# A change to a kernel

A Trainium2 kernel in raw Bass. Each change is traced through the code before it is run; then its result is given, and at the end why.

## The inputs

From the reference program:

~~~python
D_MODEL = 1024
BATCH = 1
SEQ = 512
DEPTH = 2
HEAD_DIM = 64
BLOCK = 128
A_HEADS = 8
A_KV = 2
WINDOW = 128
B_HEADS = 8
B_KV = 2
GRID_W = 64
C_WIDTH = 512
C_GROUPS = 4
C_GROUP_DIM = C_WIDTH // C_GROUPS
CHUNK = 128
N_BRANCH = 3
BRANCH_WIDTH = 512
ROPE_THETA = 10000.0
MEM_LEN = 256
X_HEADS = 4
X_HEAD_DIM = 128
X_WIDTH = X_HEADS * X_HEAD_DIM
D_FF = 2816
CONV_W = 3
ALPHA = (2 * DEPTH) ** 0.25
BETA = (8 * DEPTH) ** -0.25
LN_EPS = 1e-5
RMS_EPS = 1e-6
A_Q_W = A_HEADS * HEAD_DIM
A_KV_W = A_KV * HEAD_DIM
B_Q_W = B_HEADS * HEAD_DIM
B_KV_W = B_KV * HEAD_DIM
IN_SIZES = (A_Q_W, A_KV_W, A_KV_W, B_Q_W, B_KV_W, B_KV_W, 2 * C_WIDTH, N_BRANCH * D_MODEL)
D_IN = sum(IN_SIZES)
EPS = 1e-6
D_FF_2 = 4 * D_MODEL
N_EVEN = (DEPTH + 1) // 2
N_ODD = DEPTH // 2
BLOCK_Q = 128
REL_BUCKETS = 32
REL_MAX_DIST = 128
N_BIAS_HEADS = 8
SSD_D_INNER = D_MODEL
SSD_HEAD_DIM = 64
SSD_HEADS = SSD_D_INNER // SSD_HEAD_DIM
SSD_GROUPS = 4
SSD_STATE = 128
SSD_CONV = 4
RET_HEADS = 4
def setup_inputs(seed=0):
    out = dict(first_inputs(seed))
    for name, value in second_inputs(seed + 1).items():
        if name != "x":
            out[name + "_2"] = value
    return out
def setup_inputs(seed=0):
    import zlib
    import numpy as np
    out = dict(_drawn_inputs(seed))
    spreads = {}
    factors = {'b_gate': 4.392,
     'a_sink': 24.671,
     'b_q_gain': 8.0,
     'b_k_gain': 8.0,
     'c_ln_g': 8.0,
     'c_ln_b': 8.0,
     'c_bs': 8.0,
     'f_conv_b': 4.881,
     'e_conv_b_2': 5.837,
     'e_D_2': 16.477,
     'o_sinks_2': 8.0}
    for name, (base, spread) in spreads.items():
        noise = np.random.default_rng([zlib.crc32(name.encode()), seed]).standard_normal(out[name].shape)
        drawn = base * np.exp(spread * noise) if base else spread * noise
        out[name] = jnp.asarray(drawn.astype(out[name].dtype))
    for name, factor in factors.items():
        out[name] = (out[name] * factor).astype(out[name].dtype)
    return out
~~~

## The kernel

This version passes the check below. Parts that the changes do not touch are left out, as marked.

~~~python
from contextlib import ExitStack
import math
import numpy as np
import concourse.bass as bass
from concourse import mybir
ALU = mybir.AluOpType
ACT = mybir.ActivationFunctionType
AX = mybir.AxisListType.X
F32 = mybir.dt.float32
F32R = mybir.dt.float32r
ds = bass.ds
P = 128
S = 512
D = 1024
KD = D // P
NB = S // P
DEPTH = 2
# ... lines 18 to 24 left out
NEG = -1.0e30
# ... lines 26 to 31 left out
CONSTS = ["ident", "ones", "mean", "pair", "rotA", "rotB", "rotC", "dup0", "dup1", "tri", "flip",
          "row0", "row1", "row2", "row3"]
def constants():
# ... lines 35 to 49 left out
    mats = np.stack([c[n] for n in CONSTS], 1).astype(np.float32)
# ... lines 51 to 58 left out
    ropes = []
# ... lines 60 to 62 left out
    ropes = np.stack(ropes, 1)
    band = np.zeros((P, 3 * P), np.float32)
    j = np.arange(3 * P)
    band[np.abs(i[:, None] - (j[None] - P)) > P] = NEG
    diag = np.where(i[None] >= i[:, None], 0.0, NEG).astype(np.float32)
# ... lines 68 to 80 left out
class Seen:
    def __init__(self, sems):
        self.count = {}
        self.step = {}
        for sem_name, step in sems:
            self.count[sem_name] = 0
            self.step[sem_name] = step
    def __call__(self, sem_name, times=1):
        self.count[sem_name] += self.step[sem_name] * times
        return self.count[sem_name]
def build(nc, a, out, bias_dram):
    ctx = ExitStack()
    with ctx:
# ... lines 94 to 98 left out
        X = sb("x_t", [P, KD, S])
        XH = sb("x_high", [P, KD, S], F32R)
        XL = sb("x_low", [P, KD, S], F32R)
        T = sb("tiles", [P, TT, S])
        R = sb("split_tiles", [P, RT, S], F32R)
        MAT = sb("mats", [P, len(CONSTS), P])
        M = {n: MAT[:, i, :] for i, n in enumerate(CONSTS)}
        mask = sb("mask", [P, 3 * P])
        diag = sb("diag", [P, P])
        zero = sb("zero", [P, 1])
        prm = sb("params", [P, 400])
        st = sb("stats", [P, 64])
        T2 = sb("work", [P, 8, S])
        scale_rows = sb("scales", [P, P])
        MD = sb("modulations", [P, 96])
        c_wide = sb("c_columns", [P, KD, 32])
        G = ctx.enter_context(nc.psum_tensor("gemm", [P, 2, S], F32))
        Q = ctx.enter_context(nc.psum_tensor("scores", [P, 4, S], F32))
# ... lines 117 to 123 stand in the diff
            sem[f"w_landed{i}"] = s_
        class Engine:
            def __init__(self, kind, eng, waits):
                self.kind, self.eng = kind, eng
                self.ticks = {n: 0 for n in names}
                self.landed = [0] * WRING
# ... lines 130 to 136 stand in the diff
                self.seen = Seen([(n, 16 if "landed" in n or n == "out_stored" else 1) for n in waits])
            def tick(self, name, by=1):
                self.ticks[name] += by
                return self.ticks[name]
        def pick(src, idx):
            return src[:, idx:idx + 1, :]
        def fetch(me, w, n, cols):
# ... lines 144 to 146 left out
            if me.sp:
                if me.raw_free[s] is not None:
                    me.sp.wait_ge(sem[me.raw_free[s][0]], me.raw_free[s][1])
                me.sp.dma_start(W32[:, s, 0:n].rearrange("p (k n) -> p k n", n=cols), w).then_inc(w_landed[s], 16)
            return s, me.landed[s]
        def unit(me, w, K, src, bank, cols=P, N=S, ready=None, begin=True, end=True):
            n = K * cols
            s, landed = fetch(me, w, n, cols)
# ... lines 155 to 159 left out
            if me.pool:
# ... lines 161 to 165 left out
                me.pool.tensor_tensor(WL[:, h, 0:n], W32[:, s, 0:n], WH[:, h, 0:n].bitcast(F32),
                                      ALU.subtract).then_inc(sem["w_split"], 1)
# ... lines 168 to 177 left out
                        me.pe.wait_ge(sem["dve_step"], ready[k])
# ... lines 179 to 183 left out
        def unit_pair(me, weights, K, src, ready):
            slots, made = [], []
            for w in weights:
# ... lines 187 to 194 left out
                if me.pool:
# ... lines 196 to 200 left out
                    me.pool.tensor_tensor(WL[:, h, 0:K * P], W32[:, s, 0:K * P], WH[:, h, 0:K * P].bitcast(F32),
                                          ALU.subtract).then_inc(sem["w_split"], 1)
# ... lines 203 to 209 left out
                    me.pe.wait_ge(sem["dve_step"], ready[k])
# ... lines 211 to 227 left out
        def gemm(me, w, K, count, src, evac, N=S):
# ... lines 229 to 234 left out
        def wcols(w, lead, k0, K, c0, cols=P):
# ... lines 236 to 241 left out
        def split_tiles(me, z, hi, lo):
            if me.kind == "dve":
                me.eng.sem_inc(sem["dve_to_act"], 1)
                me.eng.wait_ge(sem["act_to_dve"], me.seen("act_to_dve"))
                me.eng.tensor_tensor(lo, z, hi.bitcast(F32), ALU.subtract).then_inc(sem["dve_done"], 1)
                me.eng.wait_ge(sem["dve_done"], me.seen("dve_done"))
            if me.kind == "act":
                me.eng.wait_ge(sem["dve_to_act"], me.seen("dve_to_act"))
                me.eng.activation(hi, z, ACT.Copy).then_inc(sem["act_done"], 1)
                me.eng.wait_ge(sem["act_done"], me.seen("act_done"))
                me.eng.sem_inc(sem["act_to_dve"], 1)
        def mm(me, o, l, r, start=True, stop=True):
            return me.eng.matmul(o, l, r, start=start, stop=stop)
        def dve(me, name, *args, **kw):
            if me.kind == "dve":
                fn = {"tt": me.eng.tensor_tensor, "ts": me.eng.tensor_scalar, "stt": me.eng.scalar_tensor_tensor,
                      "cp": me.eng.tensor_copy, "rec": me.eng.reciprocal, "max": me.eng.reduce_max}[name]
                fn(*args, **kw).then_inc(sem["dve_done"], 1)
                me.dve.wait_ge(sem["dve_done"], me.seen("dve_done"))
# ... lines 261 to 268 left out
                me.dve.sem_inc(sem["dve_to_pe"], 1)
                me.dve.wait_ge(sem["pe_to_dve"], me.seen("pe_to_dve"))
            if me.pe:
                me.pe.wait_ge(sem["dve_to_pe"], me.seen("dve_to_pe"))
                calls().then_inc(sem["pe_to_dve"], 1)
        def rstd(me, src, dst, scale, eps):
            if me.dve:
                me.dve.tensor_scalar(dst, src, scale, eps, ALU.mult, ALU.add).then_inc(sem["dve_done"], 1)
                me.dve.wait_ge(sem["dve_done"], me.seen("dve_done"))
                me.dve.sem_inc(sem["dve_to_act"], 1)
                me.dve.wait_ge(sem["act_to_dve"], me.seen("act_to_dve"))
            if me.act:
                me.act.wait_ge(sem["dve_to_act"], me.seen("dve_to_act"))
                me.act.activation(dst, dst, ACT.Sqrt).then_inc(sem["act_done"], 1)
                me.act.wait_ge(sem["act_done"], me.seen("act_done"))
                me.act.sem_inc(sem["act_to_dve"], 1)
            if me.dve:
                me.dve.reciprocal(dst, dst).then_inc(sem["dve_done"], 1)
                me.dve.wait_ge(sem["dve_done"], me.seen("dve_done"))
        def norm(me, z, dst, g, b=None, sq=None, center=True, eps=1e-5, n=KD, ratio=1.0, parts=None):
# ... lines 289 to 292 left out
                    me.dve.tensor_scalar(T[:, 23, :], O[:, 0, :], ratio, None, ALU.mult).then_inc(sem["dve_done"], 1)
                    me.dve.wait_ge(sem["dve_done"], me.seen("dve_done"))
# ... lines 295 to 298 left out
                                             ALU.subtract).then_inc(sem["dve_done"], 1)
                        me.eng.wait_ge(sem["dve_done"], me.seen("dve_done"))
                    me.eng.sem_inc(sem["dve_to_act"], 1)
            if me.kind == "act":
                for k in range(n):
                    me.eng.wait_ge(sem["dve_to_act"], me.seen("dve_to_act"))
# ... lines 305 to 309 left out
                last.then_inc(sem["pe_to_dve"], 1)
            if me.kind == "dve":
                me.eng.wait_ge(sem["pe_to_dve"], me.seen("pe_to_dve"))
# ... lines 313 to 315 left out
                    me.eng.tensor_tensor(dst[:, k, :], z[:, k, :], T[:, 23, :], ALU.mult).then_inc(sem["dve_done"], 1)
                    me.eng.wait_ge(sem["dve_done"], me.seen("dve_done"))
                    if g is not None:
                        me.eng.sem_inc(sem["dve_to_act"], 1)
            if me.kind == "act" and g is not None:
                for k in range(n):
                    me.eng.wait_ge(sem["dve_to_act"], me.seen("dve_to_act"))
                    bias = 0.0 if b is None else b[:, k:k + 1]
                    me.eng.activation(dst[:, k, :], dst[:, k, :], ACT.Identity, bias=bias,
                                      scale=g[:, k:k + 1]).then_inc(sem["act_done"], 1)
                    me.eng.wait_ge(sem["act_done"], me.seen("act_done"))
                    if parts is not None:
                        me.eng.activation(parts[0][:, k, :], dst[:, k, :], ACT.Copy).then_inc(sem["act_done"], 1)
                        me.eng.wait_ge(sem["act_done"], me.seen("act_done"))
                    me.eng.sem_inc(sem["act_to_dve"], 1)
            if me.kind == "dve" and g is not None:
                for k in range(n):
                    me.eng.wait_ge(sem["act_to_dve"], me.seen("act_to_dve"))
                    if parts is not None:
                        me.eng.tensor_tensor(parts[1][:, k, :], dst[:, k, :], parts[0][:, k, :].bitcast(F32),
                                             ALU.subtract).then_inc(sem["dve_done"], 1)
                        me.eng.wait_ge(sem["dve_done"], me.seen("dve_done"))
# ... lines 338 to 340 left out
                    me.dve.sem_inc(sem["dve_to_pe"], 1)
                    me.dve.wait_ge(sem["pe_to_dve"], me.seen("pe_to_dve"))
                if me.pe:
                    me.pe.wait_ge(sem["dve_to_pe"], me.seen("dve_to_pe"))
                    mm(me, Q[:, 0, :], M[rot], t[:, k, :]).then_inc(sem["pe_to_dve"], 1)
                if me.dve:
                    me.dve.tensor_tensor(tmp, Q[:, 0, :], sin, ALU.mult).then_inc(sem["dve_done"], 1)
                    me.dve.wait_ge(sem["dve_done"], me.seen("dve_done"))
                    me.dve.tensor_tensor(t[:, k, :], t[:, k, :], cos, ALU.mult).then_inc(sem["dve_done"], 1)
                    me.dve.wait_ge(sem["dve_done"], me.seen("dve_done"))
                    me.dve.tensor_tensor(t[:, k, :], t[:, k, :], tmp, ALU.add).then_inc(sem["dve_done"], 1)
                    me.dve.wait_ge(sem["dve_done"], me.seen("dve_done"))
        def to_natural(me, src, dst, nb=NB):
# ... lines 354 to 358 left out
                me.dve.sem_inc(sem["dve_to_pe"], 1)
                me.dve.wait_ge(sem["pe_to_dve"], me.seen("pe_to_dve"))
            if me.pe:
                me.pe.wait_ge(sem["dve_to_pe"], me.seen("dve_to_pe"))
                calls().then_inc(sem["pe_to_dve"], 1)
            if me.dve:
                me.dve.tensor_copy(dst,
                                   Q[:, 0, 0:nb * P].rearrange('p (c f) -> p c f', c=nb)).then_inc(sem["dve_done"], 1)
                me.dve.wait_ge(sem["dve_done"], me.seen("dve_done"))
        def softmax(me, maps, nk, scale, bias, pm, sink=None, nmap=4):
# ... lines 369 to 374 left out
                                                ALU.add).then_inc(sem["dve_done"], 1)
                    me.dve.wait_ge(sem["dve_done"], me.seen("dve_done"))
            if me.kind == "dve":
                me.eng.reduce_max(mx, logits[:, 0:nmap, :], AX).then_inc(sem["dve_done"], 1)
                me.eng.wait_ge(sem["dve_done"], me.seen("dve_done"))
                if sink is not None:
                    me.eng.tensor_tensor(mx, mx, sink, ALU.max).then_inc(sem["dve_done"], 1)
                    me.eng.wait_ge(sem["dve_done"], me.seen("dve_done"))
                    me.eng.tensor_tensor(sk, sink, mx, ALU.subtract).then_inc(sem["dve_done"], 1)
                    me.eng.wait_ge(sem["dve_done"], me.seen("dve_done"))
                me.eng.tensor_scalar(mx, mx, -inner, None, ALU.mult).then_inc(sem["dve_done"], 1)
                me.eng.wait_ge(sem["dve_done"], me.seen("dve_done"))
# ... lines 387 to 391 left out
            if me.dve:
                me.dve.sem_inc(sem["dve_to_act"], 1)
                me.dve.wait_ge(sem["act_to_dve"], me.seen("act_to_dve"))
            if me.act:
                me.act.wait_ge(sem["dve_to_act"], me.seen("dve_to_act"))
                for args, kw in calls:
                    me.act.activation(*args, **kw).then_inc(sem["act_done"], 1)
                    me.act.wait_ge(sem["act_done"], me.seen("act_done"))
                me.act.sem_inc(sem["act_to_dve"], 1)
            if me.kind == "dve":
                if sink is not None:
                    me.eng.tensor_tensor(sm, sm, sk, ALU.add).then_inc(sem["dve_done"], 1)
                    me.eng.wait_ge(sem["dve_done"], me.seen("dve_done"))
                me.eng.reciprocal(sm, sm).then_inc(sem["dve_done"], 1)
# ... lines 406 to 424 left out
        def gqa(me, qt, kdup, vn, first, nk_of, bias_of, sink, dst_h, dst_l, blk, g, fill=None):
# ... lines 426 to 461 left out
            split_tiles(me, o, hi, lo)
        def load(me, *pairs):
            if me.kind == "dve":
                me.eng.sem_inc(sem["dve_to_sp"], 1)
                me.eng.wait_ge(sem["in_landed"], me.seen("in_landed", len(pairs)))
            if me.kind == "sp":
                me.eng.wait_ge(sem["dve_to_sp"], me.seen("dve_to_sp"))
                for dst, src in pairs:
                    with nc.allow_non_contiguous_dma(reason="small parameter columns"):
                        me.eng.dma_start(dst, src).then_inc(sem["in_landed"], 16)
# ... lines 472 to 476 left out
        def dup_keys(me, src, dst):
            def calls():
                for g in range(2):
                    last = mm(me, Q[:, g, :], M[f"dup{g}"], src)
# ... lines 481 to 485 left out
                me.pe.wait_ge(sem["dve_to_pe"], me.seen("dve_to_pe"))
                calls().then_inc(sem["pe_to_dve"], 1)
            if me.dve:
                me.dve.tensor_copy(dst, Q[:, 0:2, :]).then_inc(sem["dve_done"], 1)
                me.dve.wait_ge(sem["dve_done"], me.seen("dve_done"))
# ... lines 491 to 499 stand in the diff
        c_act = prm[:, 320:328]
        def mod_unit(me, l, i, free):
            which, piece, k = i // 24, i % 24 // KD, i % KD
            half = (i // KD) % 2
            s_, landed = fetch(me, a["mod_w_2"][l, which][k * P:(k + 1) * P, piece * D:(piece + 1) * D]
# ... lines 505 to 507 left out
            if me.pe:
# ... lines 509 to 511 left out
                for j in range(4):
                    last = mm(me, O[32 * j:32 * j + 32, half, 0:256], c_wide[:, k, :],
# ... lines 514 to 516 left out
        def mod_out(me, l, i, read):
            half, n = (i // KD) % 2, 48 * l + 8 * (i // KD)
            kept, turned, made = me.tick("dve_step"), me.tick("pe_step"), me.tick("dve_step")
# ... lines 520 to 522 left out
            if me.pe:
                me.pe.wait_ge(sem["dve_step"], kept)
                for h in range(2):
                    last = me.pe.transpose(Q[:, 0, h * P:(h + 1) * P], T[:, 2, h * P:(h + 1) * P], M["ident"])
                last.then_inc(sem["pe_step"], 1)
            if me.dve:
                me.dve.wait_ge(sem["pe_step"], turned)
# ... lines 530 to 534 left out
            return R[:, k % 12, :], R[:, 12 + k % 12, :]
        def conv_ffn(me, l):
            c = PRM[l]
            start = me.tick("dve_step")
            if me.dve:
                me.dve.wait_ge(sem["dve_step"], start - 1)
# ... lines 541 to 553 stand in the diff
                if i < 48:
                    read = mod_unit(me, l, i, mods["made"].get(i // KD - 2, start))
                    mods["read"] = read if i % KD == KD - 1 else None
                    mods["i"] += 1
            def convolved(q, half, done):
                b, acc = half, T2[:, 2 * (q % 2) + half, :]
                tile, o = q + half * (D_FF // P), G[:, half, :]
                kc = [c["conv_k"][:, tile + 44 * j:tile + 44 * j + 1] for j in range(3)]
                first = me.tick("act_step")
                if me.act:
# ... lines 564 to 566 left out
                    me.act.activation(acc, o, ACT.Identity, bias=c["f_conv_b"][:, tile:tile + 1],
                                      scale=kc[1]).then_inc(sem["act_step"], 1)
                left, right = me.tick("dve_step"), me.tick("dve_step")
                if me.dve:
                    me.dve.wait_ge(sem["act_step"], first)
                    me.dve.scalar_tensor_tensor(acc[:, 1:S], o[:, 0:S - 1], kc[0], acc[:, 1:S], ALU.mult,
                                                ALU.add).then_inc(sem["dve_step"], 1)
                    me.dve.wait_ge(sem["dve_step"], left)
                    me.dve.scalar_tensor_tensor(acc[:, 0:S - 1], o[:, 1:S], kc[2], acc[:, 0:S - 1], ALU.mult,
# ... lines 576 to 578 left out
            def gated(q, ready):
# ... lines 580 to 591 left out
                if me.act:
# ... lines 593 to 595 left out
                    me.act.activation(hi, h, ACT.Copy).then_inc(sem["act_step"], 1)
                low[q] = me.tick("dve_step")
                if me.dve:
                    me.dve.wait_ge(sem["act_step"], high[q])
                    me.dve.tensor_tensor(lo, h, hi.bitcast(F32), ALU.subtract).then_inc(sem["dve_step"], 1)
# ... lines 601 to 638 left out
        def mean_part(me, j, added):
# ... lines 640 to 643 left out
            if me.pe:
                me.pe.wait_ge(sem["dve_step"], added)
                if j == KD - 1:
                    mm(me, O[:, 0, :], M["mean"], X[:, j, :], False, True).then_inc(sem["pe_step"], 1)
        def centred_norm(me, g, b, fills):
# ... lines 649 to 652 left out
            for j in range(KD):
                moved.append(me.tick("dve_step"))
                if me.dve:
                    me.dve.tensor_tensor(X[:, j, :], X[:, j, :], O[:, 0, :], ALU.subtract).then_inc(sem["dve_step"], 1)
            fills[0]()
            for j in range(KD):
                squared = me.tick("act_step")
                if me.act:
                    me.act.wait_ge(sem["dve_step"], moved[j])
                    me.act.activation(sq[j], X[:, j, :], ACT.Square).then_inc(sem["act_step"], 1)
# ... lines 663 to 727 left out
        def memory_turn(me, k):
            hi, lo = mem_tile(k)
            bank = k % 4
            flipped, high = me.tick("pe_step"), me.tick("act_step")
# ... lines 732 to 739 left out
            if me.act:
                me.act.wait_ge(sem["pe_step"], flipped)
                me.act.activation(hi, Q[:, bank, 0:MEM], ACT.Copy).then_inc(sem["act_step"], 1)
            me.memory_low[k] = me.tick("dve_step")
            if me.dve:
                me.dve.wait_ge(sem["act_step"], high)
                me.dve.tensor_tensor(lo, Q[:, bank, 0:MEM], hi.bitcast(F32), ALU.subtract).then_inc(sem["dve_step"], 1)
        def cross(me, l):
# ... lines 748 to 752 left out
            def keys(first, last):
                for j in range(first, last):
# ... lines 755 to 757 left out
                    if me.act:
                        me.act.wait_ge(sem["unit_done"], done)
                        me.act.activation((Kx if j < 4 else Vr)[:, j % 4 // 2, j % 2 * MEM:j % 2 * MEM + MEM],
                                          G[:, j % 2, 0:MEM], ACT.Copy).then_inc(sem["act_step"], 1)
# ... lines 762 to 765 left out
            for j in range(4):
                done = first_two[j] if j < 2 else unit(me, wcols(a["x_wq"], l, 0, KD, j * P), KD, xs, j % 2)
                kept_q[j] = me.tick("act_step")
                if me.act:
                    me.act.wait_ge(sem["unit_done"], done)
                    me.act.activation(Qx[:, j, :], G[:, j % 2, :], ACT.Copy).then_inc(sem["act_step"], 1)
                me.bank_freed[j % 2] = ("act_step", kept_q[j])
                if j == 2:
                    for h in range(4):
                        flipped = me.tick("pe_step")
# ... lines 776 to 783 left out
                        if me.act:
                            me.act.wait_ge(sem["pe_step"], flipped)
                            me.act.activation(Vn[:, h, :, :], Q[:, h, 0:MEM].rearrange("p (b f) -> p b f", b=2),
                                              ACT.Copy).then_inc(sem["act_step"], 1)
            scored, made_exp, scaled, turned, kept, split = {}, {}, {}, {}, {}, {}
            def scores(i):
                pr, blk = i // 4, i % 4
                scored[i] = me.tick("pe_step")
                if me.pe:
                    me.pe.wait_ge(sem["act_step"], max(kept_q[3], v_made[3], kept.get(i - 4, 0)))
# ... lines 794 to 825 left out
            def turn_over(i):
# ... lines 827 to 834 left out
                if me.act:
                    me.act.wait_ge(sem["pe_step"], turned[i])
                    me.act.activation(T2[:, 4 + i % 4, :], Q[:, i % 4, :], ACT.Copy).then_inc(sem["act_step"], 1)
            def values(i):
                pr, blk = i // 4, i % 4
                o = O[:, i % 2, 0:2 * P].rearrange("p (m q) -> p m q", m=2)
                valued, high = me.tick("pe_step"), me.tick("act_step")
                hi = R[:, 4 + 2 * pr:6 + 2 * pr, blk * P:(blk + 1) * P]
                lo = R[:, 16 + 2 * pr:18 + 2 * pr, blk * P:(blk + 1) * P]
                if me.pe:
                    me.pe.wait_ge(sem["act_step"], kept[i])
# ... lines 846 to 852 left out
                if me.act:
                    me.act.wait_ge(sem["pe_step"], valued)
                    me.act.activation(hi, o, ACT.Copy).then_inc(sem["act_step"], 1)
                split[i] = me.tick("dve_step")
                if me.dve:
                    me.dve.wait_ge(sem["act_step"], high)
                    me.dve.tensor_tensor(lo, o, hi.bitcast(F32), ALU.subtract).then_inc(sem["dve_step"], 1)
# ... lines 860 to 869 left out
            for j in range(KD):
# ... lines 871 to 873 left out
                if me.dve:
                    me.dve.wait_ge(sem["unit_done"], done)
                    me.dve.wait_ge(sem["act_step"], me.x_done)
                    me.dve.scalar_tensor_tensor(X[:, j, :], X[:, j, :], ALPHA, G[:, j % 2, :], ALU.mult,
                                                ALU.add).then_inc(sem["dve_step"], 1)
# ... lines 879 to 910 stand in the diff
            Aq, Ak, Av = T[:, 0:4, :], T[:, 4:6, :], T[:, 6, :].rearrange("p (c f) -> p c f", c=NB)
            Bq, Bk, Bv = T[:, 9:13, :], T[:, 13:15, :], T[:, 15, :].rearrange("p (c f) -> p c f", c=NB)
            cosA, sinA, cosB, sinB = T[:, 7, :], T[:, 8, :], T[:, 20, :], T[:, 21, :]
            V, U = T[:, 16:20, :], T[:, 9:13, :]
            mg = T[:, 16:24, :]
            vn = T2[:, 4:8, :].rearrange("p g (c f) -> p g c f", c=NB)
            wsT, wsr, cbs = T[:, 13, :], T[:, 14, :], T[:, 15, :]
# ... lines 918 to 924 stand in the diff
                me.pe.wait_ge(sem["dve_step"], fresh)
            if me.act:
                me.act.wait_ge(sem["dve_step"], fresh)
            def gelu_unit(n, dst, bank, done=None):
                done = done or unit(me, zi(n), KD, xs, bank)
# ... lines 930 to 935 left out
            def rope_in(bank, done, dst, cos, sin, tmp, gain, after):
                turned, kept = me.tick("dve_step"), me.tick("dve_step")
                if me.dve:
                    me.dve.wait_ge(sem["unit_done"], done)
                    if after is not None:
                        me.dve.wait_ge(sem["pe_step"], after)
                    if gain is None:
# ... lines 943 to 949 left out
                me.bank_freed[bank] = ("dve_step", kept)
                return turned, kept
            def rope_turn(rot, parts, dst, tmp, free, copied=None):
                turned, kept = parts
                ready = me.tick("pe_step")
                if me.pe:
                    me.pe.wait_ge(sem["dve_step"], max(turned, free))
                    if copied is not None:
                        me.pe.wait_ge(sem["act_step"], copied)
                    mm(me, O[:, 1, :], M[rot], tmp).then_inc(sem["pe_step"], 1)
                made = me.tick("dve_step")
                if me.dve:
                    me.dve.wait_ge(sem["dve_step"], kept)
# ... lines 963 to 989 left out
            for j in range(4):
                moved = me.tick("dve_step")
                if me.dve:
                    me.dve.tensor_tensor(V[:, j, :], V[:, j, :], T[:, 22, :],
                                         ALU.subtract).then_inc(sem["dve_step"], 1)
# ... lines 995 to 1001 left out
            if me.pe:
                me.pe.wait_ge(sem["tables"], me.tables_in[l])
# ... lines 1004 to 1006 left out
            if me.act:
                me.act.wait_ge(sem["pe_step"], w_turned)
                me.act.activation(wsT, Q[:, 0, :], ACT.Copy).then_inc(sem["act_step"], 1)
# ... lines 1010 to 1033 left out
            for j in range(4):
# ... lines 1035 to 1038 left out
                if me.act:
                    me.act.wait_ge(sem["dve_step"], scaled)
                    me.act.activation(V[:, j, :], V[:, j, :], ACT.Identity, bias=c["c_ln_b"][:, j:j + 1],
                                      scale=c["c_ln_g"][:, j:j + 1]).then_inc(sem["act_step"], 1)
# ... lines 1043 to 1046 left out
            if me.act:
                me.act.wait_ge(sem["unit_done"], done)
                me.act.activation(T2[:, 3, :], G[:, 1, :], ACT.Copy).then_inc(sem["act_step"], 1)
# ... lines 1050 to 1063 left out
            if me.act:
                me.act.wait_ge(sem["pe_step"], dup_a)
                me.act.activation(Ak, Q[:, 2:4, :], ACT.Copy).then_inc(sem["act_step"], 1)
                me.act.wait_ge(sem["pe_step"], av_t)
                me.act.activation(T[:, 6, :], Q[:, 1, :], ACT.Copy).then_inc(sem["act_step"], 1)
            g_u.append(gelu_unit(13, U[:, 1, :], 1))
            vn_made = []
            for g in range(4):
                turned = me.tick("pe_step")
# ... lines 1073 to 1092 left out
            for g in range(4):
# ... lines 1094 to 1103 left out
                high, low = me.tick("act_step"), me.tick("dve_step")
# ... lines 1105 to 1112 left out
            scored, turned, kept, valued, split, biased_at, made_exp, diag_made = {}, {}, {}, {}, {}, {}, {}, {}
# ... lines 1114 to 1138 left out
            def peak(s):
                blk, pr, g, kb, nkb = place(s)
                nk, at = nkb * P, 8 * (s % 2)
# ... lines 1142 to 1174 left out
            def inverse(s):
                at = 8 * (s % 2)
# ... lines 1177 to 1208 left out
            def values(s):
# ... lines 1210 to 1222 left out
                high = me.tick("act_step")
# ... lines 1224 to 1355 left out
            def after_unit(s):
# ... lines 1357 to 1389 left out
                elif s == 7:
                    flipped, v_made = me.tick("pe_step"), me.tick("act_step")
# ... lines 1392 to 1426 left out
            for d in range(KD):
                done = branch_unit(1, d, d % 2)
                branch_in(1, d, done, d % 2)
                high, low = me.tick("act_step"), me.tick("dve_step")
                if me.act:
                    me.act.wait_ge(sem["unit_done"], pending[37])
                    me.act.wait_ge(sem["dve_step"], merged[d])
                    me.act.activation(XH[:, d, :], mg[:, d, :], ACT.Copy).then_inc(sem["act_step"], 1)
                if me.dve:
                    me.dve.wait_ge(sem["act_step"], high)
                    me.dve.tensor_tensor(XL[:, d, :], mg[:, d, :], XH[:, d, :].bitcast(F32),
                                         ALU.subtract).then_inc(sem["dve_step"], 1)
# ... lines 1439 to 1464 left out
        def colsp(ap):
            return ap.rearrange("(t p) -> p t", p=P)
# ... lines 1467 to 1485 left out
        def sandwich_out(me):
            norm(me, Y, Y, gc[:, 8:16], sq=T[:, 0:8, :], center=False, eps=1e-6)
            if me.dve:
                me.dve.tensor_tensor(X[:], X[:], Y, ALU.add).then_inc(sem["dve_done"], 1)
# ... lines 1490 to 1499 left out
        def mlp(me, layer):
# ... lines 1501 to 1510 left out
            def relu2(q, b, done):
                r, h, (hi, lo) = T2[:, q % 4, :], T2[:, 4 + q % 2, :], ring(q)
                relu, high = me.tick("act_step"), me.tick("act_step")
# ... lines 1514 to 1523 left out
                if me.dve:
# ... lines 1525 to 1527 left out
                    me.dve.wait_ge(sem["act_step"], high)
                    me.dve.tensor_tensor(lo, h, hi.bitcast(F32), ALU.subtract).then_inc(sem["dve_step"], 1)
# ... lines 1530 to 1534 left out
            def down(first, last):
                if me.pe:
                    me.pe.wait_ge(sem["dve_step"], low[last - 1])
                for j in range(KD):
# ... lines 1539 to 1543 left out
                    if me.dve:
                        me.dve.wait_ge(sem["unit_done"], done)
                        if before is None:
# ... lines 1547 to 1563 left out
                me.dve.wait_ge(sem["dve_step"], added[KD - 1])
        def causal_blocks():
            return [(cs, cl) for cs in range(NB) for cl in range(cs, NB)]
        def ssd(me):
            w = a["e_w_in_2"][0]
# ... lines 1569 to 1575 stand in the diff
                 (gn, colsp(a["e_ssd_norm_2"][0])))
            def conv(j, o):
                t = T[:, j:j + 1, :]
                kc = [cw[:, j + 16 * q:j + 16 * q + 1] for q in range(4)]
                o3 = o.unsqueeze(1)
                if me.dve:
# ... lines 1582 to 1584 left out
                for d in (1, 2, 3):
                    if me.dve:
                        me.dve.scalar_tensor_tensor(t[:, :, d:S], o3[:, :, 0:S - d], kc[3 - d], t[:, :, d:S], ALU.mult,
# ... lines 1588 to 1590 left out
            if me.dve:
                me.dve.sem_inc(sem["dve_to_act"], 1)
                me.dve.wait_ge(sem["act_to_dve"], me.seen("act_to_dve"))
            if me.act:
                me.act.wait_ge(sem["dve_to_act"], me.seen("dve_to_act"))
                me.act.activation(T[:, 0:16, :], T[:, 0:16, :], ACT.Silu).then_inc(sem["act_done"], 1)
                me.act.wait_ge(sem["act_done"], me.seen("act_done"))
                me.act.sem_inc(sem["act_to_dve"], 1)
            dtT, dAT, acsT = T2[0:16, 0, :], T2[0:16, 1, :], T2[0:16, 3, :]
            for j in range(2):
                done = unit(me, w[j * 512:(j + 1) * 512, 3 * D:3 * D + 16].rearrange("(k p) n -> p k n", p=P), 4,
                            lambda k: xs(4 * j + k), j, cols=16)
# ... lines 1603 to 1610 left out
            if me.dve:
# ... lines 1612 to 1615 left out
                me.dve.sem_inc(sem["dve_to_act"], 1)
                me.dve.wait_ge(sem["act_to_dve"], me.seen("act_to_dve"))
            if me.act:
                me.act.wait_ge(sem["dve_to_act"], me.seen("dve_to_act"))
                me.act.activation(T2[0:16, 1, :], T2[0:16, 1, :], ACT.Exp).then_inc(sem["act_done"], 1)
                me.act.wait_ge(sem["act_done"], me.seen("act_done"))
                me.act.activation(alog[0:16, :], alog[0:16, :], ACT.Exp).then_inc(sem["act_done"], 1)
                me.act.wait_ge(sem["act_done"], me.seen("act_done"))
                me.act.sem_inc(sem["act_to_dve"], 1)
            if me.dve:
                me.dve.tensor_scalar(T2[0:16, 1, :], T2[0:16, 1, :], 1.0, None, ALU.add).then_inc(sem["dve_done"], 1)
                me.dve.wait_ge(sem["dve_done"], me.seen("dve_done"))
                me.dve.sem_inc(sem["dve_to_act"], 1)
                me.dve.wait_ge(sem["act_to_dve"], me.seen("act_to_dve"))
            if me.act:
                me.act.wait_ge(sem["dve_to_act"], me.seen("dve_to_act"))
                me.act.activation(T2[0:16, 1, :], T2[0:16, 1, :], ACT.Ln).then_inc(sem["act_done"], 1)
                me.act.wait_ge(sem["act_done"], me.seen("act_done"))
                me.act.sem_inc(sem["act_to_dve"], 1)
# ... lines 1635 to 1693 left out
            for g in range(4):
# ... lines 1695 to 1709 left out
                for cs in range(NB):
                    if me.dve:
                        me.dve.tensor_copy(CBm[:, cs, cs * P:S], Q[:, cs, cs * P:S]).then_inc(sem["dve_done"], 1)
# ... lines 1713 to 1720 left out
                for t in range(2):
# ... lines 1722 to 1773 left out
                    xt = T[:, ds(g * 2 + t, 1), :]
# ... lines 1775 to 1795 left out
        def bias_rows(me):
            sp = me.kind == "sp"
# ... lines 1798 to 1818 left out
        def toeplitz(me, tiles, v, heads, off, n):
# ... lines 1820 to 1823 left out
            def turned():
# ... lines 1825 to 1836 left out
        def diff(me):
            w = a["e_w_in_2"][0]
            sp = me.kind == "sp"
# ... lines 1840 to 1943 left out
        def retention(me):
            w = a["o_w_in_2"][0]
            sp = me.kind == "sp"
# ... lines 1947 to 1960 left out
            def pair(hp, last_pair):
                for i in range(2):
# ... lines 1963 to 2006 left out
                    if me.dve:
                        me.dve.sem_inc(sem["dve_to_act"], 1)
                        me.dve.wait_ge(sem["act_to_dve"], me.seen("act_to_dve"))
                    if me.act:
                        me.act.wait_ge(sem["dve_to_act"], me.seen("dve_to_act"))
                        me.act.activation(T[:, B + 4:B + 6, :], T[:, B + 4:B + 6, :],
                                          ACT.Silu).then_inc(sem["act_done"], 1)
                        me.act.wait_ge(sem["act_done"], me.seen("act_done"))
                        me.act.sem_inc(sem["act_to_dve"], 1)
# ... lines 2016 to 2033 left out
        def sliding(me):
            w = a["o_w_in_2"][0]
            sp = me.kind == "sp"
# ... lines 2037 to 2054 left out
        def from_second(me):
            cur[0] = me
            if me.dve:
                me.dve.wait_ge(sem["dve_step"], me.x_ready[-1])
# ... lines 2059 to 2074 left out
        def program(me):
            sp = me.kind == "sp"
            if me.kind == "dve":
                me.eng.memset(zero[:], 0.0).then_inc(sem["dve_done"], 1)
                me.eng.wait_ge(sem["dve_done"], me.seen("dve_done"))
# ... lines 2080 to 2115 stand in the diff
            from_second(me)
            for b in range(NB):
                def ot():
                    for k in range(KD):
                        last = me.eng.transpose(Q[:, k // 4, (k % 4) * P:(k % 4 + 1) * P],
                                                X[:, k, b * P:(b + 1) * P], M["ident"])
# ... lines 2122 to 2131 left out
            if me.kind == "dve":
                me.eng.sem_inc(sem["dve_to_sp"], 1)
            if sp:
                me.eng.wait_ge(sem["dve_to_sp"], me.seen("dve_to_sp"))
                me.eng.dma_start(out[0].rearrange("(b p) n -> p b n", p=P),
                                 T[:, 0:8, :].rearrange("p (b k) n -> p b (k n)", b=NB)).then_inc(sem["out_stored"], 16)
# ... lines 2138 to 2140 left out
        def _(eng):
            program(Engine("sp", eng, ["dve_to_sp", "out_stored"]))
# ... lines 2143 to 2176 left out
~~~

## The check

Each version is built for the chip and then run in the instruction-level simulator with its race detector on. The run must end, and the outputs must be finite and agree with the reference within bounds. A version can fail by a data race, a semaphore race, a deadlock, NaN or inf, wrong values, a read of memory that it has not written, or a refusal by the build. The simulator fills memory that was never written with NaN and refuses most reads of bytes that still belong to an earlier tile. The race detector takes semaphore waits and drains, with what follows from them, as order. Queue order serves between TensorE's matmuls and transposes, except in the row-tile case below; on another engine it does not order a compute instruction's write after an earlier compute instruction's read, whatever the distance. It also counts as data races, when nothing orders them, two engines on one PSUM bank and 32-partition quadrant, reads included; two matmuls from different row tiles of one tiling mode into one bank and quadrant; and two Pool instructions in which different Q7 cores both read or both write the same 16 partitions, the cores being counted from each operand's start partition. A wait on an engine's compute instruction covers its earlier compute instructions. Most reads of SBUF or PSUM bytes last written under another tensor's name are refused, padding included.

## Change 1, to the kernel above

~~~diff
--- before.py
+++ after.py
@@ -117,7 +117,7 @@
         O = ctx.enter_context(nc.psum_tensor("outs", [P, 2, S], F32))
         names = ["w_read", "w_split", "unit_done", "bank_free", "pe_to_dve", "dve_to_pe", "dve_to_act", "act_to_dve",
                  "act_to_pe", "dve_done", "act_done", "pool_done", "in_landed", "dve_to_sp", "out_stored",
-                 "dve_to_pool", "dve_step", "act_step", "pe_step", "params", "tables"]
+                 "dve_to_pool", "dve_step", "act_step", "pe_step", "params", "tables", "x_landed0", "x_landed1", "mats_landed", "c_landed"]
         sem = {n: ctx.enter_context(nc.semaphore(n)) for n in names}
         w_landed = [ctx.enter_context(nc.semaphore(f"w_landed{i}")) for i in range(WRING)]
         for i, s_ in enumerate(w_landed):
@@ -130,7 +130,7 @@
                 self.raw_free = [None] * WRING
                 self.loads, self.units = 0, 0
                 self.bank_freed = [None, None]
-                self.params_in, self.tables_in = {}, {}
+                self.params_in, self.tables_in, self.rows_in = {}, {}, {}
                 self.x_ready, self.x_done = None, 0
                 self.sp, self.pool, self.act, self.dve, self.pe = (eng if kind == k else None for k in
                                                                    ("sp", "pool", "act", "dve", "pe"))
@@ -491,9 +491,10 @@
         PRM = []
         for l in range(DEPTH):
             whole, at, PRM_l = sb(f"layer_params{l}", [P, 266]), 0, {}
+            PRM_l["all"] = whole
             for n, w_ in (("b_gate", 24), ("c_ln_g", 4), ("c_ln_b", 4), ("ln1_g", 8), ("ln1_b", 8), ("ln2_g", 8),
-                          ("ln2_b", 8), ("ln3_g", 8), ("ln3_b", 8), ("f_conv_b", 44), ("gains", 2), ("sink", 8),
-                          ("conv_k", 132)):
+                          ("ln2_b", 8), ("ln3_g", 8), ("ln3_b", 8), ("f_conv_b", 44), ("conv_k", 132), ("gains", 2),
+                          ("sink", 8)):
                 PRM_l[n] = whole[:, at:at + w_]
                 at += w_
             PRM.append(PRM_l)
@@ -541,13 +542,15 @@
                 me.dve.sem_inc(sem["dve_step"], 1)
             if me.act:
                 me.act.wait_ge(sem["dve_step"], start)
-            if l + 1 < DEPTH:
-                layer_params(me, l + 1, start)
             mul = {}
             high, low, gone = {}, {}, {}
             mods = {"i": 0, "made": {}, "read": None}
             def extra():
                 i = mods["i"]
+                if l + 1 < DEPTH and 4 <= i < 13:
+                    layer_rows(me, l + 1, me.sp, i - 4, start)
+                if l + 1 < DEPTH and i == 20:
+                    layer_columns(me, l + 1)
                 if mods["read"] is not None:
                     mods["made"][i // KD - 1] = mod_out(me, l, i - 1, mods["read"])
                     mods["read"] = None
@@ -879,32 +882,49 @@
                 me.bank_freed[j % 2] = ("dve_step", added)
                 mean_part(me, j, added)
             centred_norm(me, c["ln2_g"], c["ln2_b"], (lambda: None, lambda: None, lambda: None))
-        def layer_params(me, l, after):
-            c, sp = PRM[l], me.kind == "sp"
-            cols = ("b_gate", "c_ln_g", "c_ln_b", "ln1_g", "ln1_b", "ln2_g", "ln2_b", "ln3_g", "ln3_b", "f_conv_b")
-            me.params_in[l] = me.tick("params", 16 * (len(cols) + 8))
-            me.tables_in[l] = me.tick("tables", 16 * 4)
-            if me.sp:
-                with nc.allow_non_contiguous_dma(reason="small parameter columns"):
-                    if after is not None:
-                        me.sp.wait_ge(sem["dve_step"], after)
-                    me.sp.dma_start(T[:, 14, :].rearrange("p (g j) -> p g j", g=4),
-                                    a["c_ws"][l].rearrange("g i j -> i g j")).then_inc(sem["tables"], 16)
-                    me.sp.dma_start(T[:, 15, :], a["c_bs"][l:l + 1].rearrange("a g i -> a (g i)")
-                                    .broadcast_to([P, S])).then_inc(sem["tables"], 16)
-                    me.sp.dma_start(T[:, 7:9, :], a["ropes"][:, 0:2, :]).then_inc(sem["tables"], 16)
-                    me.sp.dma_start(T[:, 20:22, :], a["ropes"][:, 2:4, :]).then_inc(sem["tables"], 16)
-                    for n in cols:
-                        me.sp.dma_start(c[n], a[n][l].rearrange("(t p) -> p t", p=P)).then_inc(sem["params"], 16)
-                    for q, n in enumerate(("b_q_gain", "b_k_gain")):
-                        for h in range(2):
-                            me.sp.dma_start(c["gains"][64 * h:64 * h + 64, q:q + 1],
-                                            a[n][l:l + 1].rearrange("a p -> p a")).then_inc(sem["params"], 16)
-                    me.sp.dma_start(c["sink"], a["a_sink"][l:l + 1].broadcast_to([P, 8])).then_inc(sem["params"], 16)
-                    for j in range(3):
-                        me.sp.dma_start(c["conv_k"][:, 44 * j:44 * j + 44],
-                                        a["f_conv_k"][l, j].rearrange("(t p) -> p t", p=P)
-                                        ).then_inc(sem["params"], 16)
+        COLS = (("b_gate", 0, 24), ("c_ln_g", 24, 4), ("c_ln_b", 28, 4), ("ln1_g", 32, 8), ("ln1_b", 40, 8),
+                ("ln2_g", 48, 8), ("ln2_b", 56, 8), ("ln3_g", 64, 8), ("ln3_b", 72, 8), ("f_conv_b", 80, 44))
+        staged = T[:, 3, 0:3 * P].rearrange("p (t n) -> p t n", t=3)
+        def layer_rows(me, l, eng, part, after):
+            if part == 0:
+                me.tables_in[l], me.rows_in[l] = me.tick("tables", 16 * 4), me.tick("params", 16 * 17)
+            if eng is None:
+                return
+            if part == 0:
+                if after is not None:
+                    eng.wait_ge(sem["dve_step"], after)
+                eng.dma_start(T[:, 14, :].rearrange("p (g j) -> p g j", g=4),
+                              a["c_ws"][l].rearrange("g i j -> i g j")).then_inc(sem["tables"], 16)
+                eng.dma_start(T[:, 15, :], a["c_bs"][l:l + 1].rearrange("a g i -> a (g i)")
+                              .broadcast_to([P, S])).then_inc(sem["tables"], 16)
+            if part == 1:
+                eng.dma_start(T[:, 7:9, :], a["ropes"][:, 0:2, :]).then_inc(sem["tables"], 16)
+                eng.dma_start(T[:, 20:22, :], a["ropes"][:, 2:4, :]).then_inc(sem["tables"], 16)
+            if 2 <= part < 7:
+                for n, at, count in COLS[2 * part - 4:2 * part - 2]:
+                    eng.dma_start(staged[at:at + count, 0, :],
+                                  a[n][l].rearrange("(t p) -> t p", p=P)).then_inc(sem["params"], 16)
+            if part == 7:
+                taps = a["f_conv_k"][l].rearrange("j (t p) -> (j t) p", p=P)
+                eng.dma_start(staged[:, 1, :], taps[0:P]).then_inc(sem["params"], 16)
+                eng.dma_start(staged[0:4, 2, :], taps[P:P + 4]).then_inc(sem["params"], 16)
+                eng.dma_start(PRM[l]["sink"], a["a_sink"][l:l + 1].broadcast_to([P, 8])).then_inc(sem["params"], 16)
+            if part == 8:
+                for q, n in enumerate(("b_q_gain", "b_k_gain")):
+                    for h in range(2):
+                        eng.dma_start(staged[4 + q:5 + q, 2, 64 * h:64 * h + 64],
+                                      a[n][l:l + 1]).then_inc(sem["params"], 16)
+        def layer_columns(me, l):
+            turned, me.params_in[l] = me.tick("pe_step"), me.tick("dve_step")
+            if me.pe:
+                me.pe.wait_ge(sem["params"], me.rows_in[l])
+                for t, n in ((0, 124), (1, P), (2, 6)):
+                    last = me.pe.transpose(Q[:, 1, (0, 124, 252)[t]:(0, 124, 252)[t] + n], staged[0:n, t, :],
+                                           M["ident"][0:n, 0:n])
+                last.then_inc(sem["pe_step"], 1)
+            if me.dve:
+                me.dve.wait_ge(sem["pe_step"], turned)
+                me.dve.tensor_copy(PRM[l]["all"][:, 0:258], Q[:, 1, 0:258]).then_inc(sem["dve_step"], 1)
         def mixer(me, l):
             c = PRM[l]
             zi = lambda n: wcols(a["w_in"], l, 0, KD, n * P)
@@ -918,7 +938,8 @@
             nsink, rq = st[:, 48:56], st[:, 16:48].rearrange("p (b h) -> p b h", b=NB)
             fresh = me.tick("dve_step")
             if me.dve:
-                me.dve.wait_ge(sem["params"], me.params_in[l])
+                me.dve.wait_ge(sem["params"], me.rows_in[l])
+                me.dve.wait_ge(sem["dve_step"], me.params_in[l])
                 me.dve.wait_ge(sem["tables"], me.tables_in[l])
                 me.dve.tensor_scalar(nsink, c["sink"], -1.0, None, ALU.mult).then_inc(sem["dve_step"], 1)
             if me.pe:
@@ -1569,7 +1590,7 @@
             sp = me.kind == "sp"
             cw, cb_, dtb, alog, dsk, gn = (pc[:, 0:64], pc[:, 64:80], pc[:, 80:81], pc[:, 81:82], pc[:, 82:90],
                                            pc[:, 90:98])
-            load(me, *[(cw[:, 16 * j:16 * j + 16], colsp(a["e_conv_w_2"][0, j])) for j in range(4)],
+            load(me, (diag[:], a["diag"]), *[(cw[:, 16 * j:16 * j + 16], colsp(a["e_conv_w_2"][0, j])) for j in range(4)],
                  (cb_, colsp(a["e_conv_b_2"][0])), (dtb[0:16, :], a["e_dt_bias_2"][0:1].rearrange("a h -> h a")),
                  (alog[0:16, :], a["e_A_log_2"][0:1].rearrange("a h -> h a")),
                  *[(dsk[64 * h:64 * h + 64, :], a["e_D_2"][0:1, h::2].broadcast_to([64, 8])) for h in range(2)],
@@ -2080,36 +2101,53 @@
                 me.eng.sem_inc(sem["dve_to_pool"], 1)
             if me.kind == "pool":
                 me.eng.wait_ge(sem["dve_to_pool"], me.seen("dve_to_pool"))
-            load(me, (MAT[:], a["mats"] if sp else None), (mask[:], a["band"] if sp else None),
-                 (diag[:], a["diag"] if sp else None), (c_act, a["c_2"][0].rearrange("(t p) -> p t", p=P)),
-                 (T2[:].rearrange("p (b k) n -> p b (k n)", b=NB),
-                  a["x"][0].rearrange("(b p) n -> p b n", p=P) if sp else None))
-            layer_params(me, 0, None)
-            if me.dve:
-                me.dve.sem_inc(sem["dve_to_act"], 1)
-                me.dve.wait_ge(sem["act_to_dve"], me.seen("act_to_dve"))
+            if me.sp:
+                for h in range(2):
+                    me.sp.dma_start(T2[:, 4 * h:4 * h + 4, :],
+                                    a["x"][0][:, 512 * h:512 * h + 512].rearrange("(b p) n -> p b n", p=P)
+                                    ).then_inc(sem[f"x_landed{h}"], 16)
             if me.act:
-                me.act.wait_ge(sem["dve_to_act"], me.seen("dve_to_act"))
-                me.act.activation(c_act, c_act, ACT.Silu).then_inc(sem["act_done"], 1)
-                me.act.wait_ge(sem["act_done"], me.seen("act_done"))
-                me.act.sem_inc(sem["act_to_dve"], 1)
-            dve(me, "cp", c_wide[:], c_act.unsqueeze(2).broadcast_to([P, KD, 32]))
+                me.act.dma_start(MAT[:], a["mats"]).then_inc(sem["mats_landed"], 16)
+                with nc.allow_non_contiguous_dma(reason="one column of eight"):
+                    me.act.dma_start(c_act, a["c_2"][0].rearrange("(t p) -> p t", p=P)).then_inc(sem["c_landed"], 16)
+                me.act.dma_start(mask[:], a["band"]).then_inc(sem["c_landed"], 16)
+            for part in range(9):
+                layer_rows(me, 0, me.act, part, None)
+            me.x_ready = []
             for k in range(KD):
-                def xt():
+                flipped, kept, high = me.tick("pe_step"), me.tick("dve_step"), me.tick("act_step")
+                bank = 2 + k % 2
+                if me.pe:
+                    if k % 4 == 0:
+                        me.pe.wait_ge(sem[f"x_landed{k // 4}"], 16)
+                    if k == 0:
+                        me.pe.wait_ge(sem["mats_landed"], 16)
+                    if k >= 2:
+                        me.pe.wait_ge(sem["dve_step"], me.x_ready[k - 2])
                     for b in range(NB):
-                        last = me.eng.transpose(Q[:, 0, b * P:(b + 1) * P],
-                                                T2[:, 2 * b + k // 4, (k % 4) * P:(k % 4 + 1) * P], M["ident"])
-                    return last
-                if me.dve:
-                    me.dve.sem_inc(sem["dve_to_pe"], 1)
-                    me.dve.wait_ge(sem["pe_to_dve"], me.seen("pe_to_dve"))
-                if me.pe:
-                    me.pe.wait_ge(sem["dve_to_pe"], me.seen("dve_to_pe"))
-                    xt().then_inc(sem["pe_to_dve"], 1)
-                if me.dve:
-                    me.dve.tensor_copy(X[:, k, :], Q[:, 0, :]).then_inc(sem["dve_done"], 1)
-                    me.dve.wait_ge(sem["dve_done"], me.seen("dve_done"))
-            split_tiles(me, X[:], XH[:], XL[:])
+                        last = me.pe.transpose(Q[:, bank, b * P:(b + 1) * P],
+                                               T2[:, 4 * (k // 4) + b, (k % 4) * P:(k % 4 + 1) * P], M["ident"])
+                    last.then_inc(sem["pe_step"], 1)
+                if me.act:
+                    me.act.wait_ge(sem["pe_step"], flipped)
+                    me.act.activation(XH[:, k, :], Q[:, bank, :], ACT.Copy).then_inc(sem["act_step"], 1)
+                if me.dve:
+                    me.dve.wait_ge(sem["pe_step"], flipped)
+                    me.dve.tensor_copy(X[:, k, :], Q[:, bank, :]).then_inc(sem["dve_step"], 1)
+                me.x_ready.append(me.tick("dve_step"))
+                if me.dve:
+                    me.dve.wait_ge(sem["act_step"], high)
+                    me.dve.tensor_tensor(XL[:, k, :], Q[:, bank, :], XH[:, k, :].bitcast(F32),
+                                         ALU.subtract).then_inc(sem["dve_step"], 1)
+            layer_columns(me, 0)
+            silu, wide = me.tick("act_step"), me.tick("dve_step")
+            if me.act:
+                me.act.wait_ge(sem["c_landed"], 32)
+                me.act.activation(c_act, c_act, ACT.Silu).then_inc(sem["act_step"], 1)
+            if me.dve:
+                me.dve.wait_ge(sem["c_landed"], 32)
+                me.dve.wait_ge(sem["act_step"], silu)
+                me.dve.tensor_copy(c_wide[:], c_act.unsqueeze(2).broadcast_to([P, KD, 32])).then_inc(sem["dve_step"], 1)
             if True:
                 for l in range(DEPTH):
                     first_layer(me, l)
~~~

### Trace

1. The hunks in diff order.
 - `names` gains `x_landed0`, `x_landed1`, `mats_landed`, `c_landed`.
 - `Engine` gains `rows_in`.
 - The parameter tile gains `PRM_l["all"]`, and `conv_k` moves ahead of `gains` and `sink`.
 - `conv_ffn` drops `layer_params`; `extra` now calls `layer_rows` (i 4 to 12) and `layer_columns` (i 20).
 - `layer_params` becomes `layer_rows` (DMAs into `T[:, 3]`, the tables and sink) plus `layer_columns` (transposes into bank `Q[:, 1]`, then a DVE copy).
 - `mixer` waits on `rows_in` and then `params_in`, now a `dve_step` value.
 - `ssd` loads `diag`.
 - The prologue is rewritten: `x` from SP, constants from ACT, transposes into `Q[:, 2]` and `Q[:, 3]`, evacuation by ACT and DVE.

2. Semaphore names. The new ones are waited on directly with constants. `x_landed0` and `x_landed1` each get one DMA of 16, waited at 16. `mats_landed` gets 16, waited at 16. `c_landed` gets two DMAs, 32, and every wait asks for 32, so no partial sum can satisfy it. Closed.

3. Does the column layout match? The widths up to `f_conv_b` are 24+4+4+48+44 = 124, so `conv_k` is 124:256, `gains` 256:258, `sink` 258:266. `COLS` starts at 0, 24, 28, 32, ..., 80 and ends at 124, matching. The taps view has 132 rows, row `44*j + t`; rows 0 to 127 go to `staged[:, 1]` and 128 to 131 to `staged[0:4, 2]`. The transposes write columns 0:124, 124:252 and 252:258. Tap rows land at 124 to 255 and the gain rows 4 and 5 at 256 and 257. The copy of 0:258 leaves the DMA-written `sink` alone.

4. Does the `params` count hold? Parts 2 to 6 issue two DMAs each, 10. Part 7 issues 3 and part 8 issues 4, total 17, as in `me.tick("params", 16 * 17)`. Layer 0 waits for 272. Layer 1 waits for 544, and its rows are issued only after `dve_step` reaches `start`, long after layer 0 passed its wait. In `layer_rows`, `tables` has four DMAs, 64. The DMA page of the Trainium skill says only the full count means the data landed; both waits ask for the full sum. Closed.

5. Reads of unwritten `staged` rows? Transpose 0 reads rows 0:124 of slot 0, all filled by parts 2 to 6; transpose 1 reads 128 rows of slot 1; transpose 2 reads rows 0:6 of slot 2, four taps and two gains of 128 values each. The identity slice is `[0:n, 0:n]`. All written.

6. The `extra` calls. At i = 4, part 0 ticks the counters on every engine; i = 12 is part 8; i = 20 turns the rows. `mod_out` uses `T[:, 2]` and `Q[:, 0]`, while the new code uses `T[:, 3]` and `Q[:, 1]`. Other users of those inside `conv_ffn` stand in left-out lines. The call order relative to `start` guards the DMAs against earlier readers through the DVE.

7. `diag` no longer loads in the prologue. Whether something before `ssd` reads it stands in left-out lines. `mask` lands under `c_landed`, on which DVE and ACT wait at the prologue's end.

8. The prologue loop, ticks from base d for `dve_step`. At k = 0, `kept` = d+1; then `me.x_ready.append(me.tick("dve_step"))` gives d+2. DVE makes two increments per trip, the copy and the subtract, so `x_ready[0]` is the subtract. At k = 2 PE waits `x_ready[0]` before rewriting bank 2. Does this cover the ACT read? The subtract follows `wait_ge(sem["act_step"], high)`, so yes: the rewrite follows both readers. At k = 7 it waits `x_ready[5]`, bank 3, likewise. PE in bank 3 while DVE reads bank 2 touches different banks. Closed.

9. The two readers inside one trip. At k = 0, bank 2:
 - ACT: `wait_ge(sem["pe_step"], flipped)`, then `activation(XH[:, 0, :], Q[:, 2, :], ACT.Copy)`.
 - DVE: `wait_ge(sem["pe_step"], flipped)`, then `tensor_copy(X[:, 0, :], Q[:, 2, :])`.

 Is one ordered after the other? Both are released by the same PE increment. The DVE wait on `act_step` at `high` comes after the copy and orders only the subtract. ACT has no `dve_step` wait in the loop. So the copy and the activation read all 128 partitions of bank 2 with nothing between them. The PSUM page of the Trainium skill states that ScalarE read with VectorE read on one bank and quadrant raises `PSUM_COLLISION`, and the check counts reads. `memory_turn` differs: there DVE touches the bank only after `act_step`.

10. Could a later trip, or some other wait, order them by chance? At k = 1, ACT goes straight to `pe_step` for bank 3; DVE reaches its copy after the subtract of k = 0, which waited for ACT's activation 0, not activation 1. At k = 7 ACT waits for `flipped` of trip 7 and DVE for the same value; activation 7 and copy 7 are again unordered. The pairing repeats on all eight trips, on both banks.

11. The tail: `layer_columns` uses bank 1 with PE then DVE, ordered by `turned`. `c_wide` is copied after `silu`. Neither adds a fault.

12. Weighing: the counts, layout and bank reuse hold. The paired ACT and DVE reads of one PSUM bank in step 9 are unordered on every schedule and occur in the first trip of the prologue, before any value could go wrong. The forecast is a data race by PSUM bank conflict at `Q[:, 2, :]`; the unseen early readers of `diag` remain a lesser, later risk.

Verdict before the run: it fails with a data race (chance of passing: 4 in 100).

### Result

The version failed with a data race.

~~~text
PsumBankConflict: PSUM bank conflict (core 0): Activation READ(scores) and the earlier DVE READ(scores) both use PSUM bank 4, partitions 0-31, and nothing orders them: the earlier instruction is DVE instruction #2 and engine Activation is only synchronized with DVE instructions through #0.
Prior Instruction I-8008 : DVE TensorCopy wait:S[pe_step]>=1 out=[dt.float32@x_t_set:[[4096, 128], [1, 512]]] in=[dt.float32@scores_set+1024:[[2048, 128], [1, 512]]]  update:S[dve_step]++1
Current Instruction I-4581 : ACT Activation wait:S[pe_step]>=1 out=[dt.float32r@x_high_set:[[4096, 128], [1, 512]]] in=[dt.float32@scores_set+1024:[[2048, 128], [1, 512]], 0, 1, 0] func=ActivationFunctionType.Copy  update:S[act_step]++1
~~~

## Trying a fix

Step 9 found this: DVE copy I-8008 and ACT activation I-4581 both read scores_set+1024, PSUM bank 4, released by the same `pe_step` 1. The repair must order them; DVE's existing `act_step` wait at `high`, placed before the copy, does so on all eight trips.

~~~diff
--- before.py
+++ after.py
@@ -2134,8 +2134,8 @@
                 if me.dve:
                     me.dve.wait_ge(sem["pe_step"], flipped)
+                    me.dve.wait_ge(sem["act_step"], high)
                     me.dve.tensor_copy(X[:, k, :], Q[:, bank, :]).then_inc(sem["dve_step"], 1)
                 me.x_ready.append(me.tick("dve_step"))
                 if me.dve:
-                    me.dve.wait_ge(sem["act_step"], high)
                     me.dve.tensor_tensor(XL[:, k, :], Q[:, bank, :], XH[:, k, :].bitcast(F32),
                                          ALU.subtract).then_inc(sem["dve_step"], 1)
~~~

Both DVE reads of a trip now follow ACT's read. PE rewrites that bank only after the subtract two trips back, so ACT's next read of it follows both DVE reads. No count changes, and ACT never waits on DVE for the same trip, so no cycle arises. The remaining risk is a hidden second fault: left-out readers of `diag`, `c_wide`, `Q[:, 1]` or `T[:, 3]`. That risk looks modest. Chance of passing: 83 in 100.

The patched version passed the check.

The run confirms that the pair in the prologue loop is now ordered and that no further fault stops the check; the patched version was not run on a chip. It cures the fault: ACT's read of the bank ends before either DVE read starts. It gives up only the overlap of DVE's copy with ACT's read of that bank. The forecast's second-fault risk was a guess at left-out lines, and none appeared.

## Why change 1 failed

The rule that decides the case is that two engines on one PSUM bank and 32-partition quadrant conflict, when nothing orders them, even when both only read. It stands in the check and in the PSUM page of the Trainium skill. Before the change, DVE alone read the bank into X, and `split_tiles` then let ACT read X.

On a chip. Harm follows whenever the two reads overlap, which the shared release makes likely: that page measured colliding readers mostly getting wrong data.

The trace in hindsight. Step 9 decided it, and it holds: the `act_step` wait came too late for the copy. Step 10 holds too, in denying that a later trip orders the pair, although the message shows only the first.

The recounts of steps 3 and 4 hold: 124 columns before `conv_k`, 17 DMAs on `params`, 272 and then 544.

Step 6 (other users of `T[:, 3]` and `Q[:, 1]`) and step 7 (early readers of `diag`) rested on left-out lines. The patched version leaves both places as they were and passes the check, which settles both doubts for the simulator.

To carry over. When a change lets two engines access one PSUM bank and 32-partition quadrant, reads included, check that waits or drains, directly or through another engine, order the two accesses; a wait placed after an access does not hold that access back.
